# A change to a kernel

A Trainium2 kernel in Tile for eight cores. Each change is traced through the code before it is run; then its result is given, and at the end why.

## The inputs

From the reference program:

~~~python
D_MODEL = 2048
BATCH = 1
SEQ = 256
DEPTH = 2
GRID_W = 64
CTX_LEN = 256
HEAD_DIM = 128
BLOCK = 128
ROPE_THETA = 10000.0
EPS = 1e-6
NEG_INF = -1e30
A_HEADS = 8
A_KV_HEADS = 2
A_GROUP = A_HEADS // A_KV_HEADS
WINDOW = 128
A_WIDTH = A_HEADS * HEAD_DIM
A_KV = A_KV_HEADS * HEAD_DIM
B_WIDTH = 1024
HYENA_ORDER = 2
HYENA_BANDS = 16
HYENA_EMB = 1 + 2 * HYENA_BANDS
HYENA_HID = 64
SHORT_CONV = 3
DECAY_TARGET = 1e-2
DECAY_MAX = abs(math.log(DECAY_TARGET)) / 0.3
DECAY_MIN = abs(math.log(DECAY_TARGET)) / 1.5
C_HEADS = 8
C_KV_HEADS = 2
C_GROUP = C_HEADS // C_KV_HEADS
C_WIDTH = C_HEADS * HEAD_DIM
C_KV = C_KV_HEADS * HEAD_DIM
M_HEADS = 8
Q_LORA = 512
KV_LORA = 256
NOPE_DIM = 128
ROPE_DIM = 64
V_DIM = 128
QK_DIM = NOPE_DIM + ROPE_DIM
M_WIDTH = M_HEADS * V_DIM
BRANCH = A_WIDTH + B_WIDTH
EVEN_SPLIT = (A_WIDTH, A_KV, A_KV, 3 * B_WIDTH, BRANCH)
ODD_SPLIT = (C_WIDTH, C_KV, C_KV, Q_LORA, KV_LORA, ROPE_DIM, BRANCH)
EVEN_IN = sum(EVEN_SPLIT)
~~~

The reference program's inputs, by name, type and shape, before any split over the cores:

~~~text
x: bfloat16 [1, 256, 2048]
c: bfloat16 [1, 2048]
ctx: bfloat16 [1, 256, 2048]
c_ctx: bfloat16 [2048]
ada_w: bfloat16 [2, 2048, 6144]
ada_b: bfloat16 [2, 6144]
norm_g: bfloat16 [2, 2048]
w_out: bfloat16 [2, 2048, 2048]
ev_w_in: bfloat16 [1, 2048, 6656]
ev_qn_g: bfloat16 [1, 128]
ev_kn_g: bfloat16 [1, 128]
ev_sink: bfloat16 [1, 8]
ev_conv_w: bfloat16 [1, 3, 3072]
ev_conv_b: bfloat16 [1, 3072]
hy_w1: bfloat16 [1, 33, 64]
hy_b1: bfloat16 [1, 64]
hy_f1: bfloat16 [1, 64]
hy_w2: bfloat16 [1, 64, 64]
hy_b2: bfloat16 [1, 64]
hy_f2: bfloat16 [1, 64]
hy_w3: bfloat16 [1, 64, 4096]
hy_bias: bfloat16 [1, 2, 1024]
od_w_in: bfloat16 [1, 2048, 4416]
od_qn_g: bfloat16 [1, 128]
od_kn_g: bfloat16 [1, 128]
od_cq_g: bfloat16 [1, 512]
od_ckv_g: bfloat16 [1, 256]
od_wuq: bfloat16 [1, 512, 1536]
od_wukv: bfloat16 [1, 256, 2048]
od_mq_g: bfloat16 [1, 192]
od_mk_g: bfloat16 [1, 192]
~~~

## The kernel

This version passes the check below. Parts that the changes do not touch are left out, as marked.

~~~python
import math
import numpy as np
import ml_dtypes
import concourse.bass as bass
from concourse import mybir
BF = mybir.dt.bfloat16
F32 = mybir.dt.float32
FR = mybir.dt.float32r
ALU = mybir.AluOpType
ACT = mybir.ActivationFunctionType
AX = mybir.AxisListType
CB = ("core_a", "core_b", "hbm")
# ... lines 13 to 22 left out
def _tables():
# ... lines 24 to 38 left out
    def perm(n):
# ... lines 40 to 44 left out
        return p.T.copy()
# ... lines 46 to 72 left out
    t["ident"] = np.eye(128, dtype=np.float32)
    return t
def kernel(tc, ins, outs):
    nc = tc.nc
    V, S, P, T, DQ = nc.vector, nc.scalar, nc.gpsimd, nc.tensor, nc.sync
# ... lines 78 to 82 left out
    with es:
        cp = es.enter_context(tc.sbuf_pool(name="cp", bufs=1))
        wp = es.enter_context(tc.sbuf_pool(name="wp", bufs=1))
# ... lines 86 to 94 left out
        up = es.enter_context(tc.psum_pool(name="up", bufs=1))
        mp = es.enter_context(tc.psum_pool(name="mp", bufs=2))
        def acc(shape=(128, 512), dt=F32):
            return accp.tile(list(shape), dt, name="acc", tag="acc")
        def misc(shape=(128, 512), dt=F32):
            return mp.tile(list(shape), dt, name="misc", tag="misc")
        def mm(out, lhsT, rhs, start, stop):
            T.matmul(out, lhsT, rhs, start=start, stop=stop)
        def warm(n):
            pw = misc()
            for i in range(n):
                mm(pw[:], wo0[0][:, 0, 0:128], wo0[0][:, 0:2, :].rearrange("p a n -> p (a n)"), True, True)
        def tmp(shape, dt, tag, bufs=None):
# ... lines 108 to 149 left out
        S.dma_start(out=hw2[:], in_=ins["hy_w2"][0])
        zf = tmp((33, 256), F32, "zf")
        S.dma_start(out=zf[:], in_=tabs["zfeat"][:, :])
        hw1 = tmp((33, 64), BF, "hw1")
        S.dma_start(out=hw1[:], in_=ins["hy_w1"][0])
# ... lines 155 to 157 left out
        ident = cp.tile([128, 128], F32, name="ident")
        DQ.dma_start(out=ident[:], in_=tabs["ident"][:, :])
# ... lines 160 to 222 left out
        U0 = {(c, hl): wp.tile([128, 8, 512], BF, name=f"U0{c}{hl}", tag="u0" + "abcd"[2 * c + hl]) for c in range(2) for hl in range(2)}
# ... lines 224 to 229 left out
        def w0tail():
# ... lines 231 to 250 left out
            for i in (1, 0):
                if i == 0:
                    DQ.dma_start(out=w1r[:], in_=wod[:, :, 2048:2368])
                    DQ.dma_start(out=wuq[:], in_=ins["od_wuq"][0].rearrange("(k p) n -> p k n", p=128))
                    DQ.dma_start(out=wukv[:], in_=ins["od_wukv"][0].rearrange("(k p) n -> p k n", p=128))
# ... lines 256 to 266 left out
        wukv = wp.tile([128, 2, 256], BF, name="wukv")
# ... lines 268 to 286 left out
        def rows_bc(r, n=4, out=None):
            pb = out if out is not None else misc((128, 512))
            for i in range(n):
# ... lines 290 to 292 left out
                V.scalar_tensor_tensor(dl[:], identb[:], r[:, i:i + 1], dh[:], op0=ALU.mult, op1=ALU.subtract)
# ... lines 294 to 296 left out
        V.tensor_copy(identb[:], ident[:])
        pc = misc((128, 32), BF)
# ... lines 299 to 303 left out
        V.tensor_tensor(scb[:, 1].rearrange("p s k -> p (s k)"), cs[:], scb[:, 0].rearrange("p s k -> p (s k)"), op=ALU.subtract)
        xown = cp.tile([128, 2, 512], BF, name="xown")
        pxo = misc((128, 2, 512), BF)
# ... lines 307 to 310 left out
        pvh = misc((128, 20), BF)
# ... lines 312 to 316 left out
        pa01 = acc((128, 2, 2, 2))
# ... lines 318 to 323 left out
        def ada_mm(l, part, pa=None):
            pa = misc((128, 2, 2, 2)) if pa is None else pa
# ... lines 326 to 344 left out
        def sin_layer(ps, bi, fi):
# ... lines 346 to 349 left out
            V.tensor_scalar(n[:], n[:], MAGIC, None, op0=ALU.subtract)
# ... lines 351 to 362 left out
        def warm0(n):
            pw = misc()
# ... lines 365 to 379 left out
        p1 = misc((64, 256))
        mm(p1[:], hw1f[:], zf[:], True, True)
        warm0(1)
        prb = acc()
# ... lines 384 to 387 left out
        for i in range(4):
            V.tensor_scalar(dhl[:, 0, i, :], identb[:], rst[:, i:i + 1], None, op0=ALU.mult)
            if i == 0:
                V.tensor_tensor(rl0[:], rst[:], rh0[:], op=ALU.subtract)
# ... lines 392 to 398 left out
        pa00 = acc((128, 2, 2, 2))
# ... lines 400 to 407 left out
        for c in range(2):
# ... lines 409 to 413 left out
            for s in range(2):
                sl = slice(s * 256, s * 256 + 256)
                V.scalar_tensor_tensor(us[c, 1][:, sl], xa[:, c, sl], adar[0, 0][:, c, s:s + 1], us[c, 0][:, sl], op0=ALU.add, op1=ALU.subtract)
# ... lines 417 to 428 left out
        pz, px1, px2, pgb = acc(), acc(), acc(), acc()
        piece(pz, "z", 0)
        p2 = misc((64, 256))
# ... lines 432 to 436 left out
        V.tensor_tensor(h2h[:, 1, :], h2[:], h2h[:, 0, :], op=ALU.subtract)
# ... lines 438 to 442 left out
        for c in range(2):
            ph = misc((128, 4, 128))
# ... lines 445 to 452 left out
            V.tensor_tensor(sd[:, c, 1], hd[:, :, 0, :], hd[:, :, 1, :], op=ALU.subtract)
        piece(px1, "x1", 2)
        pn = misc((128, 2, 2, 128))
# ... lines 456 to 458 left out
        S.copy(hn[:], pn[:])
# ... lines 460 to 464 left out
        pvb = misc((128, 32), BF)
# ... lines 466 to 485 left out
        pny = misc((128, 2, 128))
# ... lines 487 to 495 left out
        S.copy(KD[:], KA[:])
        V.tensor_tensor(KD[0:1, 0], pny[0:1], hin[0:1], op=ALU.mult)
        next_phase("p2")
        def lc_tr(zt):
            pzt = misc((128, 2, 2, 128))
            for c in range(2):
                for s in range(2):
                    T.transpose(pzt[:, c, s, :], zt[:, s, c * 128:(c + 1) * 128], ident[:])
            zT = tmp((128, 2, 256), FR, "zT")
            S.copy(zT[:], pzt[:].rearrange("p c s n -> p c (s n)"))
            return zT
        def lc_dft(zT, order):
# ... lines 508 to 517 left out
            V.tensor_tensor(Y[:, 0:2], m1[:], m2[:], op=ALU.subtract)
# ... lines 519 to 524 left out
        def lc_inv(Y, zt, order, xm, zname):
            py = misc((128, 2, 256))
# ... lines 527 to 533 left out
        def tokss(ps, n, d, r_name, its=2):
            sq = tmp((128, 512), FR, "sq")
            S.activation(sq[0:d, 0:n], ps, ACT.Square)
            pss = misc((128, 4, 2))
# ... lines 538 to 552 left out
        def rope(o, n, tab, pm, d=128):
            pr = misc((128, 512))
# ... lines 555 to 560 left out
        def split(dst, src):
            S.copy(dst[0], src)
            V.tensor_tensor(dst[1], src, dst[0], op=ALU.subtract)
# ... lines 564 to 586 left out
        pkk = acc((128, 128))
        pvo = acc((128, 128))
# ... lines 589 to 598 left out
        S.copy(kvs[:, 256:384], pvo[:])
# ... lines 600 to 609 left out
        pssk = misc((128, 2))
# ... lines 611 to 613 left out
        pq = acc()
# ... lines 615 to 617 left out
        prk = rows_bc(rk, 1, out=acc())
# ... lines 619 to 638 left out
        qsc = cp.tile([128, 4], F32, name="qsc")
        V.tensor_scalar(qsc[:, 0:1], vec("eq"), 128 ** -0.5, None, op0=ALU.mult)
        V.tensor_scalar(qsc[:, 1:2], vec("oq"), 128 ** -0.5, None, op0=ALU.mult)
        V.tensor_scalar(qsc[:, 2:3], vec("mqn"), 192 ** -0.5, None, op0=ALU.mult)
        V.tensor_scalar(qsc[:, 3:4], vec("mqr"), 192 ** -0.5, None, op0=ALU.mult)
# ... lines 644 to 646 left out
        qn = gained(pq[:], qsc[:, 0:1], 512)
        sqq = tmp((128, 512), FR, "sq")
        S.activation(sqq[:], pq[:], ACT.Square)
        pga = acc()
# ... lines 651 to 658 left out
        S.copy(qhl[:, 0, :], qn[:])
        for h in range(2):
            V.tensor_copy(khl[:, h, :].rearrange("p (r t) -> p r t", r=4), KVG0[:, ds(kvh * 4, 4), h * 128:(h + 1) * 128])
        V.tensor_tensor(qhl[:, 1, :], qn[:], qhl[:, 0, :], op=ALU.subtract)
        P.tensor_copy(v0[:], KVG0[:, ds(kvh * 4, 4), 256:384])
        pssq = misc((128, 4, 2))
# ... lines 665 to 697 left out
        def av(e, dg, nk, oT, q0, vch):
            pp = misc((128, 512))
# ... lines 700 to 708 left out
        def score0(qt):
            lat = qt < 2
            nk, k0 = (512, 0) if lat else (256, 256)
            ps = up.tile([128, 512], F32, name="ps", tag=f"u{qt % 2}") if qt != 2 else acc()
# ... lines 713 to 724 left out
        pys = [acc((128, 2, 256)), acc((128, 2, 256))]
# ... lines 726 to 729 left out
        def pT0_of(qt):
            e, zs = ez[qt]
            n = NK0[qt] // 128
            pp = misc((128, 512))
# ... lines 734 to 736 left out
            (S.copy if qt % 2 else V.tensor_copy)(pT[:, 0:n * 128], pp[:, 0:n * 128])
# ... lines 738 to 746 left out
        po = [None, acc()]
# ... lines 748 to 790 left out
        V.tensor_tensor(b1[:, :, 1, :], adar[1, 0][:], b1[:, :, 0, :], op=ALU.subtract)
# ... lines 792 to 802 left out
        w1a.append(wp.tile([128, 4, 1024], BF, name="w1a2", tag="ob0"))
# ... lines 804 to 827 left out
        UG = [wp.tile([128, 8, 512], BF, name=f"UG{i}", tag="u0" + "ca"[i]) for i in range(2)]
# ... lines 829 to 837 left out
        for s in range(2):
            for c in range(2):
                V.scalar_tensor_tensor(ha[:, c, SL[s]], pys[s][:, c, :], gA[:, c, s:s + 1], xA[:, c, SL[s]], op0=ALU.mult, op1=ALU.add)
            for c in range(2):
                src = ha[:, c, SL[s]].rearrange("p (S t) -> p S t", S=8)
                S.copy(ut[:, :, c, 0, s, :], src)
                V.tensor_tensor(ut[:, :, c, 1, s, :], src, ut[:, :, c, 0, s, :], op=ALU.subtract)
# ... lines 845 to 849 left out
        pw = misc()
# ... lines 851 to 865 left out
        pss = misc((128, 4, 2))
# ... lines 867 to 873 left out
        for c in range(2):
            S.copy(ul[0][:, c, :].rearrange("p (S t) -> p S t", S=8), ut[:, :, c, 0, 0, :])
# ... lines 876 to 896 left out
        pmkv, pmq = acc((128, 2, 64)), acc((128, 4, 32))
# ... lines 898 to 906 left out
        for q_ in range(2):
            V.tensor_tensor(down[:, q_, :], ident[:, ds(tb * 32, 32)], rst1[:, ds(2 * q_ + kvh, 1)].to_broadcast([128, 32]), op=ALU.mult)
# ... lines 909 to 914 left out
        def bc_f32(pb, r, n, p=128, w=128):
            for i in range(n):
                d = tmp((128, 128), F32, "bcd", 6)
                if i % 2 == 0:
                    S.activation(d[0:p, 0:w], ident[0:p, 0:w], ACT.Copy, scale=r[:, i:i + 1])
                else:
                    V.tensor_scalar(d[0:p, 0:w], ident[0:p, 0:w], r[:, i:i + 1], None, op0=ALU.mult)
# ... lines 922 to 952 left out
        pk1 = acc((128, 2, 64))
# ... lines 954 to 958 left out
        psa = misc((64, 2, 2))
# ... lines 960 to 962 left out
        pmr = acc((128, 64))
# ... lines 964 to 981 left out
        pba = misc((128, 96))
        bc_f32(pba, ra, 1, 64, 64)
        da = tmp((64, 32), F32, "da")
        V.tensor_scalar(da[0:32, :], ident[0:32, 0:32], ra[0:32, 1:2], None, op0=ALU.mult)
# ... lines 986 to 989 left out
        psb = misc((64, 3, 2))
# ... lines 991 to 997 left out
        S.copy(mkv_v[:, :, 0, :], tmkv[:])
        V.tensor_tensor(tmq[:], tmqg[:], pba[:, 64:96].unsqueeze(1).to_broadcast([128, 4, 32]), op=ALU.mult)
        S.copy(mq_v[:, :, 0, :], tmq[:])
# ... lines 1001 to 1005 left out
        for i in range(2):
            S.activation(dr[i][:], ident[:], ACT.Copy, scale=rst1[:, i:i + 1])
# ... lines 1008 to 1011 left out
        def fill_a():
            yield V.tensor_tensor(mkv_v[:, :, 1, :], tmkv[:], mkv_v[:, :, 0, :], op=ALU.subtract)
            yield V.tensor_tensor(mq_v[:, :, 1, :], tmq[:], mq_v[:, :, 0, :], op=ALU.subtract)
# ... lines 1015 to 1023 left out
        pq1 = acc()
# ... lines 1025 to 1032 left out
        phr = misc((128, 2, 256))
        for a in range(2):
            for c in range(2):
                T.transpose(phr[:, a, c * 128:(c + 1) * 128], hs[:, c, a * 128:(a + 1) * 128], ident[:])
        pbb = misc((128, 3, 64))
        bc_f32(pbb[:].rearrange("p a t -> p (a t)"), rbb, 3, 64, 64)
        S.copy(h1r[:], phr[:])
        V.scalar_tensor_tensor(tk[:], tk[:], vec("ok"), pbb[:, 0:2, :], op0=ALU.mult, op1=ALU.mult)
        V.scalar_tensor_tensor(tmr[0:64], tmr[0:64], vec("mkr", 0, 64), pbb[0:64, 2:3, :], op0=ALU.mult, op1=ALU.mult)
        tl = tmp((128, 2, 32), F32, "tl")
        V.tensor_copy(tl[:], tk[:, :, 0:32])
        q1mm(4)
        pa12_mm(1)
        prk1 = misc((128, 3, 32))
        mm(prk1[:, 0:2, :], perm[:], tl[:], True, True)
        mm(prk1[0:64, 2, :], perm64[:], tmr[0:64, 0, 0:32], True, True)
        V.tensor_tensor(tk[:, :, 0:32], tl[:], r128o[:, 0:1, :].to_broadcast([128, 2, 32]), op=ALU.mult)
        rm = tmp((128, 2, 32), F32, "rm")
        rm2 = tmp((64, 2, 32), F32, "rm2")
        V.tensor_tensor(rm2[:, 1, :], tmr[0:64, 0, 0:32], r64o[:, 0, :], op=ALU.mult)
        ada_post(1, 2, pa12)
        gd = tmp((128, 2, 128), F32, "rdiag", 1)
        for c in range(2):
            S.activation(gd[:, c, :], ones_m[:], ACT.Copy, scale=adar[1, 2][:, c, 0:1])
        V.tensor_tensor(rm[:], prk1[:, 0:2, :], r128o[:, 1:2, :].to_broadcast([128, 2, 32]), op=ALU.mult)
        V.tensor_tensor(rm2[:, 0, :], prk1[0:64, 2, :], r64o[:, 1, :], op=ALU.mult)
        V.tensor_tensor(tk[:, :, 0:32], tk[:, :, 0:32], rm[:], op=ALU.add)
        V.tensor_tensor(tmr[0:64, 0, 0:32], rm2[:, 0, :], rm2[:, 1, :], op=ALU.add)
        split((ks_v[:, :, 0, :], ks_v[:, :, 1, :]), tk[:])
        split((mkr_v[0:64, 0, :], mkr_v[0:64, 1, :]), tmr[0:64, 0, :])
        cc.remote_dma_broadcast_einops(KVb[:], KSb[:], remote_sem=cc.sems[1], repeat="R p f -> S p R f")
        for i, d in enumerate((KVa[:], KVb[:])):
            cc.wait_inc(cc.sems[i], 16, acquire=[d])
        cctx.__exit__(None, None, None)
        V.tensor_copy(w1g[1][0:1, 0, 0:2], KSb[0:1, 0:2])
        load_w1g(1)
        load_wo1(0)
        load_wo1(1)
        def mqg(a, h):
            o = 256 + 64 * a + 32 * h
            return KVa[:, :, o:o + 32]
        def mkvg(a, h):
            o = 128 * a + 64 * h
            return KVa[:, :, o:o + 64]
        def krg(h):
            return KVb[0:64, :, 384 + 64 * h:448 + 64 * h]
        pg1 = [None, None]
        def gproj(h, k0, k1_):
            if k0 == 0:
                pg1[h] = acc()
                bias_mm(pg1[h][:, 256:260], lambda k: w1g[h][:, k, :], 128)
            for k in range(k0, k1_):
                mm(pg1[h][:, 0:256], w1g[h][:, k, :], ugr(k, 0), k == 0, k == 15)
        gb1 = tmp((128, 3, 2), F32, "gb1")
        pkn = acc()
        for a in range(2):
            for h in range(2):
                mm(pkn[:], wukv[:, a, 0:128], mkvg(a, h), a == 0 and h == 0, a == 1 and h == 1)
        pqn = up.tile([128, 512], F32, name="pqn", tag="u0")
        for a in range(4):
            for h in range(2):
                mm(pqn[:, 0:256], wuq[:, a, 0:128], mqg(a, h), a == 0 and h == 0, a == 3 and h == 1)
        pqr = up.tile([128, 512], F32, name="pqr", tag="u1")
        for a in range(4):
            for h in range(2):
                mm(pqr[0:64, 0:256], wuq[:, a, 128:192], mqg(a, h), a == 0 and h == 0, a == 3 and h == 1)
        skn = tmp((128, 512), FR, "sq")
        S.activation(skn[:], pkn[:], ACT.Square)
        sqn = tmp((128, 256), FR, "sq_n")
        sqr_ = tmp((64, 256), FR, "sq_r")
        qmr = tmp((64, 256), F32, "qmr")
        S.activation(sqn[:], pqn[:, 0:256], ACT.Square)
        S.activation(sqr_[:], pqr[0:64, 0:256], ACT.Square)
        S.activation(qmr[:], pqr[0:64, 0:256], ACT.Copy, scale=qsc[0:64, 3:4])
        q1mm(6)
        psm = misc((128, 8, 2))
        for i in range(4):
            mm(psm[:, i, :], skn[:, i * 128:(i + 1) * 128], ones1[:, 0:2], True, True)
        for i in range(2):
            mm(psm[:, 4 + i, :], sqn[:, i * 128:(i + 1) * 128], ones1[:, 0:2], True, True)
        for i in range(2):
            mm(psm[:, 6 + i, :], sqr_[:, i * 128:(i + 1) * 128], ones1[0:64, 0:2], True, True)
        prr = pqr[:, 256:512]
        mm(prr[0:64, :], perm64[:], qmr[:], True, True)
        rb1 = misc()
        for i in range(2):
            mm(rb1[:, i * 128:(i + 1) * 128], ones_m[:], dr[i][:], True, True)
        rbS = tmp((128, 256), F32, "rbS")
# ... lines 1121 to 1126 stand in the diff
        v1T = tmp((128, 8, 64), BF, "v1T")
        VG = KVb[:, :, 256:384].rearrange("p r (a t) -> p r a t", a=2)
        P.tensor_copy(v1T[:], VG[:, :, ds(kvh, 1), :].rearrange("p r o t -> p r (o t)"))
        mkvh = wp.tile([128, 2, 512], BF, name="mkvh", tag="ob1")
        for a in range(2):
            P.tensor_copy(mkvh[:, a, :].rearrange("p (r t) -> p r t", r=8), mkvg(a, 0))
        xm_ = tmp((128, 8), F32, "xm_")
        rmm = tmp((128, 8), F32, "rmm")
        V.tensor_scalar(xm_[:, 0:6], psm[:, 0:6, 0], 1.0 / 128, EPS, op0=ALU.mult, op1=ALU.add)
        V.tensor_scalar(xm_[:, 6:8], psm[:, 6:8, 0], 1.0 / 64, EPS, op0=ALU.mult, op1=ALU.add)
        kmn = wp.tile([128, 512], F32, name="kmn", tag="w1a0")
        qmnhl = tmp((128, 2, 256), BF, "qmnhl")
        qmrhl = tmp((64, 2, 256), BF, "qmrhl")
        S.activation(kmn[:], pkn[:], ACT.Copy, scale=vec("mkn"))
        S.activation(qmnhl[:, 0, :], pqn[:, 0:256], ACT.Copy, scale=qsc[:, 2:3])
        g1 = [None, None]
        def ggate(h):
            V.tensor_copy(gb1[:, h, 0:1], pg1[h][:, 258:259])
            t = tmp((128, 256), F32, "tg", 2)
            yield V.tensor_tensor(t[:], pg1[h][:, 0:256], rbS[:, 0:256], op=ALU.mult)
            V.tensor_tensor(gb1[:, h, 1:2], pg1[h][:, 256:257], gb1[:, h, 0:1], op=ALU.add)
            V.tensor_scalar(gb1[:, h, 0:1], gb1[:, h, 1:2], 0.5, None, op0=ALU.mult)
            yield
            th = tmp((128, 256), F32, "gth2", 2)
            yield S.activation(th[:], t[:], ACT.Tanh, scale=0.5, bias=gb1[:, h, 0:1])
            yield V.tensor_scalar(t[:], t[:], gb1[:, h, 1:2], None, op0=ALU.add)
            g1[h] = tmp((128, 256), F32, f"gate1{h}")
            yield V.scalar_tensor_tensor(g1[h][:], th[:], 1.0, t[:], op0=ALU.add, op1=ALU.mult)
        def score_c(qt):
            qs = slice(qt * 128, (qt + 1) * 128)
            ps = acc()
            for n_, (a, b) in enumerate(PASS):
                mm(ps[:], q1hl[:, a, qs], k1[:, b].rearrange("p r t -> p (r t)"), n_ == 0, n_ == 2)
            return ps
        tq = tmp((128, 256), F32, "tq")
        q1hl = tmp((128, 2, 256), BF, "q1hl")
        sq_q = tmp((128, 256), FR, "sq_q")
        q1 = tmp((128, 512), F32, "hq", 2)
        def fill_q():
# ... lines 1166 to 1174 stand in the diff
        V.tensor_tensor(tq[:], pq1[:, 0:256], rbS[:, 0:256], op=ALU.mult)
        V.tensor_tensor(gb1[:, 2, 1:2], pq1[:, 256:257], gb1[:, 2, 0:1], op=ALU.add)
# ... lines 1177 to 1195 stand in the diff
        V.tensor_tensor(rr[:], rr[:], rmm[:, 6:8], op=ALU.mult)
        dk, dq = [], []
        for r_, n_, dl_ in ((rmm, 4, dk), (rr, 2, dq)):
            for i in range(n_):
                d = tmp((128, 128), F32, "bcd", 6)
                dl_.append(d)
                if i % 2 == 0:
                    S.activation(d[:], ident[:], ACT.Copy, scale=r_[:, i:i + 1])
                else:
                    V.tensor_scalar(d[:], ident[:], r_[:, i:i + 1], None, op0=ALU.mult)
        m2 = tmp((128, 256), F32, "ropem2")
        V.tensor_tensor(m2[:], q1[:, 0:256], r128[:, 0, :], op=ALU.mult)
        m = tmp((128, 256), F32, "ropem")
        rq1 = tmp((128, 2), F32, "rq1")
# ... lines 1210 to 1216 stand in the diff
        pqb = up.tile([128, 512], F32, name="pqb", tag="u1")
        for i in range(2):
            mm(pqb[:, i * 128:(i + 1) * 128], ones_m[:], dq[i][:], True, True)
        def fill_b():
            yield V.tensor_tensor(m[:], prq[:, 0:256], r128[:, 1, :], op=ALU.mult)
            yield
            yield V.tensor_tensor(q1[:, 0:256], m2[:], m[:], op=ALU.add)
            S.copy(q1hl[:, 0, :], q1[:, 0:256])
            yield
            yield
            yield V.tensor_tensor(q1hl[:, 1, :], q1[:, 0:256], q1hl[:, 0, :], op=ALU.subtract)
# ... lines 1228 to 1233 stand in the diff
            yield
            yield V.tensor_tensor(qmrhl[:, 1, :], qmr[:], qmrhl[:, 0, :], op=ALU.subtract)
        kmnhl = tmp((128, 2, 512), BF, "kmnhl")
        weave(rq1_chain, fill_b())
        V.tensor_scalar(nr[:, 0:2], rq1[:], -1.0, None, op0=ALU.mult)
        def score_m(qt):
            qs = slice(qt * 128, (qt + 1) * 128)
            ps = up.tile([128, 512], F32, name="psm", tag=f"u{qt}")
            for n_, (a, b) in enumerate(PASS):
                mm(ps[:], qmnhl[:, a, qs], kmnhl[:, b, :], n_ == 0, False)
            for n_, (a, b) in enumerate(PASS):
                mm(ps[:], qmrhl[:, a, qs], krg(b), False, n_ == 2)
            return ps
        def pT_of(e, dg, on_act):
            pp = misc((128, 512))
            for c in range(4):
                mm(pp[:, c * 128:(c + 1) * 128], e[:, c * 128:(c + 1) * 128], dg[:], True, True)
            pT = tmp((128, 512), BF, "sm_pT", 2)
            (S.copy if on_act else V.tensor_copy)(pT[:], pp[:])
            return pT
# ... lines 1254 to 1259 stand in the diff
            T.transpose(pvv[:, c, :], v1T[:, 2 * c:2 * c + 2, :].rearrange("p r t -> p (r t)"), identb[:])
        sc.append(score_c(1))
        nmc, ezc = [], []
        nmc.append(sm_max(sc[0], 512, nr[:, 0:1]))
        ezc.append(sm_exp(sc[0], 512, nmc[0], rq1[:, 0:1]))
        gproj(1, 0, 4)
        sm_ = [score_m(0), score_m(1)]
        nmc.append(sm_max(sc[1], 512, nr[:, 1:2]))
        ezc.append(sm_exp(sc[1], 512, nmc[1], rq1[:, 1:2]))
        v1 = tmp((128, 4, 128), BF, "v1")
        S.copy(v1[:], pvv[:])
        dgc = [sm_diag(ezc[0][1])]
        g0, g1_ = ggate(0), ggate(1)
        for _ in range(3):
            next(g0)
        nmm = [sm_max(sm_[0], 512, nr[:, 2:3])]
        ezm = [sm_exp(sm_[0], 512, nmm[0], rmm[:, 4:5])]
        pT = pT_of(ezc[0][0], dgc[0], True)
        dgc.append(sm_diag(ezc[1][1]))
        next(g0)
        nmm.append(sm_max(sm_[1], 512, nr[:, 3:4]))
        ezm.append(sm_exp(sm_[1], 512, nmm[1], rmm[:, 5:6]))
        pT2 = pT_of(ezc[1][0], dgc[1], False)
        for _ in g0:
            pass
        gproj(1, 4, 8)
        po1 = [acc(), acc()]
        av1(pT, po1[0], 0, v1)
        gproj(1, 8, 16)
        av1(pT2, po1[1], 0, v1)
        o1 = {(h, i): tmp((128, 128), BF, f"o1{h}{i}") for h in range(2) for i in range(2)}
        OG = {(h, i): wp.tile([128, 8, 128], BF, name=f"OG{h}{i}", tag=("oa", "w1a0", "idft", "w1r")[2 * h + i]) for h in range(2) for i in range(2)}
        cctx = tc.collective(replica_groups=G8, shared_outs=[t[:] for t in OG.values()], sems=4)
        cc = cctx.__enter__()
        def send_o(h, i, po):
            V.tensor_tensor(o1[h, i][:], po[:, 0:128], g1[h][:, i * 128:(i + 1) * 128], op=ALU.mult)
            cc.remote_dma_broadcast_einops(OG[h, i][:], o1[h, i][:], remote_sem=cc.sems[2 * h + i], repeat="R p f -> S p R f")
        send_o(0, 0, po1[0])
        dgm = [sm_diag(ezm[0][1])]
        dgm.append(sm_diag(ezm[1][1]))
        send_o(0, 1, po1[1])
        pT = pT_of(ezm[0][0], dgm[0], False)
        pT2 = pT_of(ezm[1][0], dgm[1], True)
        next(g1_)
        next(g1_)
        next(g1_)
        for _ in g1_:
            pass
        po2 = [acc(), acc()]
        av1(pT, po2[0], 0, vm)
        av1(pT2, po2[1], 0, vm)
        for i in range(2):
            send_o(1, i, po2[i])
        for k_ in OG:
            cc.wait_inc(cc.sems[2 * k_[0] + k_[1]], 16, acquire=[OG[k_][:]])
        cctx.__exit__(None, None, None)
        fo = [tmp((128, 256), BF, f"fo{a}") for a in range(2)]
        pf = [acc(), acc()]
        for a in range(2):
            for R in range(8):
                mm(pf[a][:, 0:256], OG[0, a][:, R, :], wo1[0][:, R, :], R == 0, False)
        for a in range(2):
            for R in range(8):
                mm(pf[a][:, 0:256], OG[1, a][:, R, :], wo1[1][:, R, :], False, R == 7)
            ft = tmp((128, 256), F32, "ft", 2)
            V.tensor_tensor(ft[:], pf[a][:, 0:256], grow[:], op=ALU.mult)
            V.tensor_tensor(fo[a][:], ft[:], h1r[:, a, :], op=ALU.add)
        FO = [wp.tile([128, 8, 256], BF, name=f"FO{a}", tag="u0" + "ca"[a]) for a in range(2)]
        gathers([(FO[a][:], fo[a][:]) for a in range(2)])
        for a in range(2):
            DQ.dma_start(out=outs[0][0, a * 128:(a + 1) * 128, :].rearrange("p (r n) -> p r n", r=8), in_=FO[a][:])
        man.__exit__(None, None, None)
        next_phase(None)
~~~

## The check

Each version is built for the chip and then run in the instruction-level simulator with its race detector on. The run must end, and the outputs must be finite and agree with the reference within bounds. A version can fail by a data race, a semaphore race, a deadlock, NaN or inf, wrong values, a read of memory that it has not written, or a refusal by the build. The simulator fills memory that was never written with NaN and refuses most reads of bytes that still belong to an earlier tile. Tile gives a tile its slot at its first write; tiles of one tag take their slots in the order in which the code first writes them, while other ready work may be reordered; a deadlock over slots is found when the kernel is built.

## Change 1, to the kernel above

~~~diff
--- before.py
+++ after.py
@@ -1121,6 +1121,10 @@
         S.copy(rbS[:], rb1[:, 0:256])
         q1mm(10)
         grow = tmp((128, 256), F32, "grow")
+        pg = misc((128, 256))
+        for c in range(2):
+            mm(pg[:, c * 128:(c + 1) * 128], gd[:, c, :], ident[:], True, True)
+        S.copy(grow[:], pg[:])
         k1 = wp.tile([128, 2, 8, 64], BF, name="k1", tag="ob0")
         KG = KVb[:, :, 0:256].rearrange("p r (a f) -> p r a f", a=2)
         P.tensor_copy(k1[:].rearrange("p h r t -> p r h t"), KG[:, :, ds(kvh, 1), :].rearrange("p r o (h t) -> p r (o h) t", h=2))
@@ -1166,9 +1170,10 @@
             m3 = tmp((128, 256), F32, "ropem2")
             yield V.tensor_tensor(m3[0:64], qmr[:], r64[:, 0, :], op=ALU.mult)
             m4 = tmp((128, 256), F32, "ropem")
+            yield
             yield V.tensor_tensor(m4[0:64], prr[0:64, 0:256], r64[:, 1, :], op=ALU.mult)
+            yield
             yield V.tensor_tensor(qmr[:], m3[0:64], m4[0:64], op=ALU.add)
-            yield V.scalar_tensor_tensor(qmnhl[:, 1, :], pqn[:, 0:256], qsc[:, 2:3], qmnhl[:, 0, :], op0=ALU.mult, op1=ALU.subtract)
         nr = tmp((128, 4), F32, "nr")
         weave(rsqrt_g(rmm[:], xm_[:], None, 8), fill_q())
         V.tensor_copy(gb1[:, 2, 0:1], pq1[:, 258:259])
@@ -1177,19 +1182,16 @@
         V.tensor_scalar(tq[:], tq[:], gb1[:, 2, 1:2], None, op0=ALU.add)
         S.activation(q1[:, 0:256], tq[:], ACT.Copy, scale=qsc[:, 1:2])
         S.activation(sq_q[:], tq[:], ACT.Square)
-        gproj(0, 0, 16)
-        pg = misc((128, 256))
-        for c in range(2):
-            mm(pg[:, c * 128:(c + 1) * 128], gd[:, c, :], ident[:], True, True)
-        pvm = acc((128, 4, 128))
-        for c in range(4):
-            for a in range(2):
-                mm(pvm[:, c, :], mkvh[:, a, c * 128:(c + 1) * 128], wukv[:, a, 128:256], a == 0, a == 1)
+        gproj(0, 0, 8)
         prq = misc((128, 512))
         psq = misc((128, 2, 2))
         mm(prq[:, 0:256], perm[:], q1[:, 0:256], True, True)
         for i in range(2):
             mm(psq[:, i, :], sq_q[:, i * 128:(i + 1) * 128], ones1[:, 0:2], True, True)
+        pvm = acc((128, 4, 128))
+        for c in range(4):
+            for a in range(2):
+                mm(pvm[:, c, :], mkvh[:, a, c * 128:(c + 1) * 128], wukv[:, a, 128:256], a == 0, a == 1)
         rr = tmp((128, 2), F32, "rr")
         V.scalar_tensor_tensor(rr[:], xm_[:, 4:6], -2.0, rmm[:, 4:6], op0=ALU.mult, op1=ALU.mult)
         V.tensor_scalar(nr[:, 2:4], rmm[:, 4:6], -1.0, None, op0=ALU.mult)
@@ -1210,7 +1212,6 @@
         rq1_chain = rsqrt_g(rq1[:], psq[:, 0:2, 0], 1.0 / 128, 2)
         vm = tmp((128, 4, 128), BF, "vm")
         S.copy(vm[:], pvm[:])
-        S.copy(grow[:], pg[:])
         pkb = up.tile([128, 512], F32, name="pkb", tag="u0")
         for i in range(4):
             mm(pkb[:, i * 128:(i + 1) * 128], ones_m[:], dk[i][:], True, True)
@@ -1228,6 +1229,7 @@
             yield V.tensor_tensor(kmn[:], kmn[:], pkb[:], op=ALU.mult)
             S.copy(kmnhl[:, 0, :], kmn[:])
             yield V.tensor_tensor(qmr[:], qmr[:], pqb[0:64, 0:256], op=ALU.mult)
+            V.scalar_tensor_tensor(qmnhl[:, 1, :], pqn[:, 0:256], qsc[:, 2:3], qmnhl[:, 0, :], op0=ALU.mult, op1=ALU.subtract)
             S.copy(qmrhl[:, 0, :], qmr[:])
             yield
             P.tensor_tensor(kmnhl[:, 1, :], kmn[:], kmnhl[:, 0, :], op=ALU.subtract)
@@ -1254,6 +1256,7 @@
         def av1(pT, oT, q0, v):
             for c in range(4):
                 mm(oT[:, q0:q0 + 128], v[:, c, :], pT[:, c * 128:(c + 1) * 128], c == 0, c == 3)
+        gproj(0, 8, 16)
         sc = [score_c(0)]
         pvv = misc((128, 4, 128), BF)
         for c in range(4):
~~~

### Trace

1. Hunks in diff order.
 - Hunk 1: `pg` (tag `misc`, 2 buffers) and `S.copy(grow[:], pg[:])` move up, directly behind `q1mm(10)`.
 - Hunk 2: `fill_q` gains two bare yields and loses the write of `qmnhl[:, 1, :]`, which reads `pqn` (`up`, tag `u0`).
 - Hunk 3: `gproj(0, 0, 16)` becomes `gproj(0, 0, 8)`; the old `pg` block goes; `pvm` (tag `acc`) moves behind `psq`.
 - Hunk 4: the old `grow` copy goes.
 - Hunk 5: the `qmnhl[:, 1, :]` write appears in `fill_b`, after the reads of `pkb` and `pqb`.
 - Hunk 6: `gproj(0, 8, 16)` appears before `score_c(0)`.

2. Does the early `pg` find its operands and a slot? `gd` is written by one `S.activation` line, in a loop over two columns blocks, well above, `ident` is constant, and `grow` is allocated one line earlier. The `misc` order is `psm`, `rb1`, `pg`, `prq`, `psq`. `pg` takes the slot of `psm` or `rb1`, whichever is free. `psm` is read only by the two `xm_` lines, printed later. Those lines need only the `psm` matmuls, issued before `pg`, so they do not wait on `pg`. `rb1` is read by `S.copy(rbS[:], rb1[:, 0:256])`, just above. No cycle.

3. `prq` and `psq` then need two slots. Their releasers are `S.copy(rbS...)`, the `xm_` pair and the new early `S.copy(grow...)`. None of these reads `prq` or `psq`. Previously `psq` waited for a `grow` copy written after it; now that copy precedes it. The value of `grow` is the same product, and its first reader is `ft`, at the end.

4. Does the split projection still accumulate? The call with `k0 == 0` allocates `pg1[0]`, runs `bias_mm` into columns 256:260, then k = 0 with start, through k = 7. The second call runs k = 8 to 15 with start false and stop at 15. A start clears the written-bits of its whole bank on the 32-partition quadrants that it writes, by the Trainium skill's PSUM page, so another start in that bank between the halves would lose the sum there. Between them come `prq`, `psq`, `pvm`, `pkb` and `pqb`, all other tiles. `pg1[0]` is still live, because k = 8 to 15 and `ggate(0)` access it later, so its bank is not handed on. `g0` first advances after the second call, hence on a complete sum.

5. Do the `acc` slots run out? The code order of first writes among `pq1`, `pkn`, `pg1[0]`, `pvm`, `score_c(0)` is unchanged. The pool's depth is in left-out lines. `pg1[0]` was already held until `ggate(0)`, so its lifetime has not grown. `pkn` leaves after the `kmn` activation, `pq1` after the `gb1`/`tq` lines, `pvm` after `S.copy(vm...)`; none waits on `score_c`. `gproj(0, 8, 16)` needs no new slot.

6. Do the extra yields drop work? `fill_q` had four yields and has five. `weave` and `rsqrt_g` are left out. `fill_b`, with 11 yields, runs through the same pair, and its last line writes `qmrhl[:, 1, :]`, which `score_m` needs. That makes truncation at five unlikely; the added line in `fill_b` carries no yield and precedes that last one.

7. Does moving the `pqn` read past `pkb` deadlock? `pkb` has tag `u0` in a pool with `bufs=1`, so `mm(pkb[:, ...` cannot begin until `pqn` has no accessor left, and the last is now the `qmnhl[:, 1, :]` line. In code, that line stands on VectorE behind `V.tensor_tensor(kmn[:], kmn[:], pkb[:]...)`. Frozen in code order, VectorE would wait for `pkb`, `pkb` for `pqn`, and `pqn` for VectorE: a closed ring.

8. Is that order forced? The moved line reads `pqn`, `qsc` and `qmnhl[:, 0, :]`, all produced before `pkb`, and writes a half of `qmnhl` that no intervening line touches. It has no data edge to `kmn` or `pkb`. Only code order puts it behind, and other ready work may be reordered: with the `kmn` product not ready, the scheduler can issue the moved line, freeing `u0`. What `man` does is left out; a mode that pins order would close the ring.

9. Is the moved operand legal and in time? It has one PSUM tensor, one bf16 SBUF tensor and a `[128, 1]` scalar, as before. `weave(rq1_chain, fill_b())` stands ahead of `score_m`, so both halves of `qmnhl` are written first. `pkb` cannot overwrite `pqn` early, because its slot is released only after all accessors.

10. Weighing: the riskiest new access is the late read of `pqn` behind `pkb` in `u0`. It is closed by its operand list, which holds nothing derived from `pkb`, so the slot wait resolves by reordering. The likeliest failure is a build-time slot deadlock there, should order be pinned. The forecast is a pass, with that reservation.

Verdict before the run: it passes the check (chance of passing: 60 in 100).

### Result

The version deadlocked.

~~~text
concourse.bass_interp.DeadlockException: Deadlock detected!
Tile OG01_2378 (needed by I-2381, InstRemoteDMABroadcastHostgenTriggerAnt from kernel.py::1296) is waiting for a slot of tag 'w1a0' of pool 'wp' (bufs=1); all of that tag's slots are held by kmn_2106.
Tile pkb_2199 (needed by I-2200, InstMatmult from kernel.py::102) is waiting for a slot of tag 'u0' of pool 'up' (bufs=1); all of that tag's slots are held by pqn_2033.
If the tiles on a line above must be live at the same time, raise bufs= for their tag or give some of them another tag.
Core 0, ins I-2201, InstMatmult from kernel.py::102 deadlocked waiting for instruction I-2200, InstMatmult from kernel.py::102 to start in instruction I-2201
Core 0, ins I-2202, InstMatmult from kernel.py::102 deadlocked waiting for instruction I-2201, InstMatmult from kernel.py::102 to start in instruction I-2202
Core 0, ins I-2223, InstTensorTensor from kernel.py::1229 deadlocked waiting for instruction I-2201, InstMatmult from kernel.py::102 to complete in instruction I-2223
Core 0, ins I-2223, InstTensorTensor from kernel.py::1229 deadlocked waiting for instruction I-2200, InstMatmult from /
~~~

## Trying a fix

Step 7 found it: `pkb_2199` (I-2200) waits for `u0`, held by `pqn_2033`, while I-2223, the `kmn` product at 1229, waits for I-2200 ahead of the moved read. `OG01` behind `kmn_2106` follows; the message is cut. The `pqn` read must precede `pkb`.

~~~diff
--- before.py
+++ after.py
@@ -1213,4 +1213,5 @@
         vm = tmp((128, 4, 128), BF, "vm")
         S.copy(vm[:], pvm[:])
+        V.scalar_tensor_tensor(qmnhl[:, 1, :], pqn[:, 0:256], qsc[:, 2:3], qmnhl[:, 0, :], op0=ALU.mult, op1=ALU.subtract)
         pkb = up.tile([128, 512], F32, name="pkb", tag="u0")
         for i in range(4):
@@ -1230,5 +1231,4 @@
             S.copy(kmnhl[:, 0, :], kmn[:])
             yield V.tensor_tensor(qmr[:], qmr[:], pqb[0:64, 0:256], op=ALU.mult)
-            V.scalar_tensor_tensor(qmnhl[:, 1, :], pqn[:, 0:256], qsc[:, 2:3], qmnhl[:, 0, :], op0=ALU.mult, op1=ALU.subtract)
             S.copy(qmrhl[:, 0, :], qmr[:])
             yield
~~~

The last read of `pqn` now stands before the first `pkb` matmul and needs nothing from it, so `u0` is released even with the order kept. `pqb` has no such ring, since the last `pqr` read stays in `fill_q`. The remaining risk is a hidden wait over `acc` or `misc` slots, whose left-out users and `weave` cannot be checked; the printed releases all precede their waiters, so a pass is likely. Chance of passing: 88 in 100.

The patched version passed the check.

The run confirms that reading `pqn` before `pkb` is first written cures the deadlock; it was not run on a chip. Given up is the late place in `fill_b`. "the printed releases all precede their waiters" is too broad: the `xm_` lines, which release `psm`, stand after `pg`; the `rbS` copy, which releases `rb1`, precedes it. The other hunks ran only together.

## Why change 1 failed

A tile in a one-buffer tag gets its slot only when the last access to the previous tile is over, so, where an engine keeps its written order, no instruction before that access on its engine may need the new tile. The slot wait is in the message and the order of the lines is in the code. That VectorE kept this order is borne out by the run of the patched version, which moves only this line. Before the change the line stood in `fill_q`, woven in before `pkb` was first written.

On a chip. The build stops while the instructions are being ordered, so no program exists and nothing reaches a chip.

The trace in hindsight. Step 7 found the exact ring, and step 8 dismissed it. It took the absence of a data edge to mean that the scheduler would lift the moved line over the `kmn` product. The setup says that other ready work may be reordered, not that it must be, and nothing printed promises a rescue here. The code itself pointed the other way: it interleaves VectorE work by hand with `weave`, bare `yield`s and `next(g0)`, effort that makes sense where written order is largely kept. It also closes a scope with `man.__exit__(None, None, None)`, whose opening and effect are left out.

Step 10 repeated the claim as its closing argument, though it did name this deadlock as the likeliest failure. The counts of step 6 hold: `fill_b` has 11 yields, and `fill_q` has four before and five after.

To carry over. When a change moves the last read of a tile in a one-buffer tag below the first write of the next tile of that tag, check whether the read now stands behind an instruction of its engine that needs the new tile, directly or through other instructions. If it does, and the written order of that engine is pinned, count the ring as a deadlock.
